# A change to a kernel

A Trainium2 kernel in raw Bass. Each change is traced through the code before it is run; then its result is given, and at the end why.

## The inputs

From the reference program:

~~~python
D_MODEL = 1024
BATCH = 1
SEQ = 128
DEPTH = 2
DEC_BATCH = 1
DEC_SEQ = 512
PAST_LEN = 128
GRID_W = 64
POS_BASE = 10000.0
N_EVEN = (DEPTH + 1) // 2
N_ODD = DEPTH // 2
N_DIR = 2
A_HEADS = 12
A_HEAD_DIM = 64
D_A = A_HEADS * A_HEAD_DIM
DECAY_LORA = 64
AAA_LORA = 64
GATE_LORA = 128
B_GROUPS = 4
B_GROUP_DIM = 64
D_B = B_GROUPS * B_GROUP_DIM
D_C = 512
CONV_WIDTH = 31
D_HEADS = 4
D_HEAD_DIM = 128
D_D = D_HEADS * D_HEAD_DIM
CHUNK = 128
N_EXPERTS = 16
D_EXPERT = 1024
EC_FACTOR = 2
RMS_EPS = 1e-6
LN_EPS = 1e-5
GN_EPS = 64e-5
kernel_name = 'hybrid_rwkv7_fnet_conformer_gmlp_ec_moe_diffusion_step'
~~~

The reference program's inputs, by name, type and shape:

~~~text
x_prompt: float32 [1, 128, 1024]
x_sample: float32 [1, 512, 1024]
state_wkv: float32 [1, 1, 2, 12, 64, 64]
c: float32 [1, 1024]
c_ctx: float32 [1024]
mod_w: float32 [2, 1024, 6144]
mod_b: float32 [2, 6144]
norm_mix: float32 [2, 1024]
norm_ffn: float32 [2, 1024]
final_norm: float32 [1024]
ev_w_in: float32 [1, 1024, 2560]
ev_w_out: float32 [1, 1024, 1024]
ev_mu_rkv: float32 [1, 3, 768]
ev_mu_wag: float32 [1, 3, 1024]
ev_w0: float32 [1, 2, 768]
ev_w1: float32 [1, 2, 1024, 64]
ev_w2: float32 [1, 2, 64, 768]
ev_a0: float32 [1, 2, 768]
ev_a1: float32 [1, 2, 1024, 64]
ev_a2: float32 [1, 2, 64, 768]
ev_g1: float32 [1, 1024, 128]
ev_g2: float32 [1, 128, 768]
ev_k_k: float32 [1, 768]
ev_k_a: float32 [1, 768]
ev_r_k: float32 [1, 12, 64]
ev_gn_w: float32 [1, 768]
ev_gn_b: float32 [1, 768]
od_w_in: float32 [1, 1024, 2048]
od_w_out: float32 [1, 1024, 1024]
od_conv_w: float32 [1, 31, 512]
od_conv_b: float32 [1, 512]
od_cln_g: float32 [1, 512]
od_cln_b: float32 [1, 512]
od_vln_g: float32 [1, 512]
od_vln_b: float32 [1, 512]
od_w_s: float32 [1, 4, 128, 128]
od_b_s: float32 [1, 4, 128]
moe_router: float32 [2, 1024, 16]
moe_router_b: float32 [2, 16]
moe_w_gate: float32 [2, 16, 1024, 1024]
moe_w_up: float32 [2, 16, 1024, 1024]
moe_w_down: float32 [2, 16, 1024, 1024]
~~~

## The kernel

This version passes the check below. Parts that the changes do not touch are left out, as marked.

~~~python
from contextlib import ExitStack, contextmanager
import numpy as np
import concourse.bass as bass
from concourse import mybir
ALU = mybir.AluOpType
ACT = mybir.ActivationFunctionType
AX = mybir.AxisListType
F32 = mybir.dt.float32
F32R = mybir.dt.float32r
U8 = mybir.dt.uint8
U32 = mybir.dt.uint32
P = 128
D = 1024
KC = D // P
NS, NP = 512, 128
T = NS + NP
# ... lines 17 to 21 left out
E = 16
CAPS, CAPP = 2 * NS // E, 2 * NP // E
CAP = CAPS + CAPP
# ... lines 25 to 49 left out
def build(nc, t):
    ctx = ExitStack()
    with ctx:
# ... lines 53 to 56 left out
        def sem(name):
            if name.startswith(("slab", "act_done", "dve_done", "pool_done", "sp_done", "pe_done", "swdma")):
                if name not in lasting:
                    lasting[name] = ctx.enter_context(nc.semaphore(name))
                return lasting[name]
            if name not in passing:
                passing[name] = scope[-1].enter_context(nc.semaphore(name))
            return passing[name]
# ... lines 65 to 83 left out
        work = {}
        ps = ctx.enter_context(nc.psum_tensor("ps", [P, 8, 512], F32))
        psf = ps[:, :, :].rearrange("p b n -> p (b n)")
        def pair(q):
            return psf[:, q * 1024:q * 1024 + T]
# ... lines 89 to 95 left out
        def sum_x(pe, k, q=3):
            pe.wait_ge(sem("xsq_ready"), 4).then_inc(sem("xsq_ready"), -4)
            for a, b in ((0, NS), (NS, T)):
                for i in range(4):
                    last = pe.matmul(pair(q)[32 * i:32 * i + 32, a:b], mean1024[:, 0:32], h[:, i, a:b], start=k == 0, stop=k == 1, tile_position=(0, 32 * i))
# ... lines 101 to 104 left out
        def copy_sums(act, q=3):
            act.wait_ge(sem("xsums_ready"), 1).then_inc(sem("xsums_ready"), -1)
            act.activation(h[:, 4], pair(q), ACT.Copy).then_inc(sem("xsums_copied"), 1)
# ... lines 108 to 112 left out
        def keep_busy(pe, bank, n):
            for _ in range(n):
                pe.matmul(ps[:, bank, 0:P], ident, ident, start=True, stop=True)
        def V(name, a=0, b=None):
            lo, hi = VEC[name]
            return vec[:, lo + a:(lo + b) if b is not None else hi]
        def C(name):
            lo, hi = CST[name]
            return cst[:, lo:hi] if hi <= NKEEP else work["tables"][:, lo - NKEEP:hi - NKEEP]
        class Carve:
            def __init__(self, at=0):
                self.at = at
                self.area, self.size = work["area"], work["size"]
# ... lines 126 to 135 left out
        ident = C("ident")
        for name in [f"slab{n}" for n in range(8)] + ["slab_free"] + ["act_done", "dve_done", "pool_done", "sp_done", "pe_done"]:
            sem(name)
        act_done, dve_done, pool_done, sp_done = (sem(e + "_done") for e in ("act", "dve", "pool", "sp"))
        @contextmanager
        def mixer_memory(layer):
            with ExitStack() as mem:
                mix = mem.enter_context(nc.sbuf_tensor(f"mix_{layer}", [P, KC, T], F32))
                lora = mem.enter_context(nc.sbuf_tensor(f"lora_{layer}", [P, 3, T], F32))
                tables = mem.enter_context(nc.sbuf_tensor(f"tables_{layer}", [P, NCST - NKEEP], F32))
                m8 = mem.enter_context(nc.sbuf_tensor(f"m8_{layer}", [P, LEVELS, 2, 2 * HD], U8))
                size = 32416
                area = mem.enter_context(nc.sbuf_tensor(f"wk_{layer}", [P, size], F32))
# ... lines 149 to 166 stand in the diff
                tile("val", [CAP, E + 2])
                work.update(area=work["raw"][:, RAW - 1:].rearrange("p a c n -> p (a c n)"), size=4 * D)
                yield
                work.clear()
        def root_rates(act, q=3):
# ... lines 172 to 175 left out
        def spread_rates(pe):
            pe.wait_ge(sem("rate_ready"), 1).then_inc(sem("rate_ready"), -1)
            for tt in range(NT):
                last = pe.matmul(pair(0)[:, tt * P:(tt + 1) * P], bcast(tokstat[:, 1, tt], 1, P), ident, start=True, stop=True)
            last.then_inc(sem("spread"), 1)
        def scale_x(dve, l, n):
            dve.wait_ge(sem("spread"), 1).then_inc(sem("spread"), -1)
            def prompt(c):
                dve.wait_ge(sem("scaled_d"), 1).then_inc(sem("scaled_d"), -1)
                dve.tensor_scalar(h[:, c, NS:T], h[:, c, NS:T], gain[:, 2 * l + n, c, 1:2], mod[:, l, 3 * n, c, 1:2], ALU.mult, ALU.add).then_inc(sem("h_prompt"), 1)
# ... lines 186 to 191 left out
        def shift_x(act, l, n):
            for c in range(KC):
                act.wait_ge(sem("scaled"), 1).then_inc(sem("scaled"), -1)
                act.activation(h[:, c, 0:NS], h[:, c, 0:NS], ACT.Identity, scale=gain[:, 2 * l + n, c, 0:1], bias=mod[:, l, 3 * n, c, 0:1]).then_inc(sem("h_sample"), 1)
        def norm(l, n, prefetch=None):
            with stage() as block:
                @block.scalar
                def _(act):
                    root_rates(act)
                    if n is not None:
# ... lines 202 to 208 left out
                def _(dve):
                    token_rates(dve)
                    if n is not None:
                        scale_x(dve, l, n)
                        dve.wait_ge(sem("h_prompt"), KC).then_inc(sem("h_prompt"), -KC)
                    else:
                        dve.wait_ge(sem("spread"), 1).then_inc(sem("spread"), -1)
# ... lines 216 to 218 left out
                def _(sp):
                    if n is None:
# ... lines 221 to 239 left out
        RING, PARTS, EARLY, HERE, BESIDE = 3, 12, 2, 12, 6
# ... lines 241 to 246 left out
        def load_mods(sp, n):
            sp.wait_ge(sem("slab_free"), 1).then_inc(sem("slab_free"), -1)
            l, part, k = n // 12, n // 2 % 6, n % 2
            sp.dma_start(mod_ring()[:, n % RING], t["mod_w"][l, k * 512:(k + 1) * 512, part * D:(part + 1) * D].rearrange("(c p) n -> p c n", p=P)).then_inc(sem(f"slab{n % RING}"), 16)
        def mod_slab(pe, n):
            k, i = n % 2, n // 2 - (EARLY if n >= 2 * EARLY else 0)
            first, final = n in (0, 2 * EARLY), n in (2 * EARLY - 1, 2 * PARTS - 1)
            if n == 2 * EARLY:
                pe.wait_ge(sem("mod_read"), 1).then_inc(sem("mod_read"), -1)
            pe.wait_ge(sem(f"slab{n % RING}"), 16).then_inc(sem(f"slab{n % RING}"), -16)
# ... lines 257 to 260 left out
            last.then_inc(sem("slab_free"), 1)
# ... lines 262 to 269 left out
        def copy_rows(act):
            act.wait_ge(sem("rows_ready"), 1).then_inc(sem("rows_ready"), -1)
            act.activation(mod_rows(), psf[:, 6 * 512:8 * 512], ACT.Copy).then_inc(sem("rows_copied"), 1)
        def take_mods(dve, a, b, bank=6):
# ... lines 274 to 277 left out
            for i in range(b - a):
                dve.tensor_tensor(out[:, i], got[:, i], bcast(bias[:, i], 2, 2), ALU.add).then_inc(dve_done, 1)
# ... lines 280 to 282 left out
        def take_gain(dve, l, n):
            part, g = ((1, "norm_mix"), (4, "norm_ffn"))[n]
            dve.scalar_tensor_tensor(gain[:, 2 * l + n], mod[:, l, part], 1.0,
                                        bcast(V(g, 8 * l, 8 * l + 8), 2, 2), ALU.add, ALU.mult).then_inc(dve_done, 1)
            dve.wait_ge(dve_done, 1).then_inc(dve_done, -1)
        def opening():
# ... lines 289 to 293 left out
            th = cv(KC, 2)
# ... lines 295 to 307 left out
            with stage() as block:
                @block.sync
                def _(sp):
                    sp.sem_inc(sem("slab_free"), RING)
                    sp.dma_start(vec[:, :], t["vec"]).then_inc(sem("vec_in"), 16)
                    sp.dma_start(cst[:, :], t["cst"][:, 0:NKEEP]).then_inc(sem("const_in"), 16)
                    sp.dma_start(work["tables"][:, :], t["cst"][:, NKEEP:]).then_inc(sem("const_in"), 16)
# ... lines 315 to 334 left out
                def _(pool):
                    pool.memset(mean1024[:, :], 1.0 / D).then_inc(pool_done, 1)
# ... lines 337 to 346 left out
                    for c in range(KC):
                        g = x[:, c, 0:NS].rearrange("p (r w) -> p r w", w=64)
                        pos = bcast(row[:, c], 2, 64) if c < 4 else bcast(col[:, c - 4], 1, 8)
                        pool.tensor_tensor(g, g, pos, ALU.add).then_inc(pool_done, 1)
# ... lines 351 to 354 left out
                    pool.tensor_copy(work["m8"][:, :, :, :].rearrange("p l z n -> p (l z n)"), m32).then_inc(pool_done, 1)
# ... lines 356 to 422 left out
                def _(act):
# ... lines 424 to 428 left out
                    act.activation(th, V("cond").rearrange("p (c r) -> p c r", r=2), ACT.Tanh, scale=0.5).then_inc(act_done, 1)
# ... lines 430 to 436 left out
                    for c in range(KC):
                        act.wait_ge(sem("scaled"), 1).then_inc(sem("scaled"), -1)
                        act.activation(h[:, c, 0:NS], h[:, c, 0:NS], ACT.Identity, scale=gain[:, 0, c, 0:1], bias=mod[:, 0, 0, c, 0:1]).then_inc(act_done, 1)
                        done("h_sample", "h_mixed")
                    act.wait_ge(sem("u_ready"), 1).then_inc(sem("u_ready"), -1)
                    for m in range(2):
                        act.activation(ufeat[:, m], pair(1 + m), ACT.Copy).then_inc(act_done, 1)
                    act.wait_ge(act_done, 2).then_inc(act_done, -2)
                    act.sem_inc(sem("u_sbuf"), 1)
                    for tt in range(NT):
                        act.wait_ge(sem("utok_ready"), 1).then_inc(sem("utok_ready"), -1)
                        act.activation(utok[:, tt].rearrange("p m k n -> p (m k n)"), ps[:, tt % 2], ACT.Copy).then_inc(sem("utok_copied"), 1)
                    for m in range(2):
                        act.wait_ge(sem("fourier_ready"), 1).then_inc(sem("fourier_ready"), -1)
                        act.activation(mix[:, HP + m], pair(1 + m), ACT.Copy).then_inc(sem("fourier_read"), 1)
                    for s in range(3):
                        act.wait_ge(sem("lora_ready"), 1).then_inc(sem("lora_ready"), -1)
                        act.activation(lora[:, s], pair(s), ACT.Copy if s == 1 else ACT.Tanh, scale=(1.0, 1.0, 0.5)[s]).then_inc(act_done, 1)
# ... lines 455 to 481 left out
                    dve.wait_ge(sem("th"), 1).then_inc(sem("th"), -1)
# ... lines 483 to 491 left out
                    dve.wait_ge(sem("spread"), 1).then_inc(sem("spread"), -1)
# ... lines 493 to 515 left out
        def even_heads():
# ... lines 517 to 547 left out
            raw, shf, rkv, kk = x[:, 0:2], x[:, 2:4], x[:, 4:7], x[:, 7]
# ... lines 549 to 561 left out
            CORNERS = ((0, 2, 0), (2, NT, 1))
# ... lines 563 to 571 left out
            with stage() as block:
# ... lines 573 to 592 left out
                    sp.wait_ge(sem("slab_free"), RING).then_inc(sem("slab_free"), -RING)
# ... lines 594 to 620 left out
                def _(pe):
                    HALF = ((0, HD), (HD, P))
# ... lines 623 to 676 left out
                    def heads(following):
# ... lines 678 to 718 left out
                        def correct(q):
# ... lines 720 to 723 left out
                            if q < NT:
                                for k, (lo, hi) in enumerate(HALF):
                                    to, te = HALF[1 - k]
                                    pe.matmul(ps[to:te, zb, 0:4 * HD].rearrange("p (u n) -> p u n", u=4), eye64[lo:hi],
                                              mat[lo:hi, g, :, :, 0, lo:hi].rearrange("p z h n -> p (z h) n"), start=True, stop=True)
                            for z in range(2):
                                for hh in range(2):
# ... lines 731 to 733 left out
                                    for k, (lo, hi) in enumerate(HALF):
                                        if q >= NZ - NT and k == z:
                                            continue
                                        to, te = HALF[1 - k] if q >= NT else (lo, hi)
                                        lhs, rhs = (invT(g, z, hh, lo, hi), yw[lo:hi, g, z, hh]) if q >= NT else (mat[lo:hi, g, z, hh, 0, lo:hi], eye64[lo:hi])
                                        last = pe.matmul(ps[to:te, zb + 1, slotN(z, hh):slotN(z, hh) + HD], lhs, rhs, start=True, stop=True)
                            last.then_inc(sem("z_ready"), 1)
                        def middle(u):
# ... lines 742 to 744 left out
                            for z in range(2):
                                for hh in range(2):
                                    for k, (lo, hi) in enumerate(HALF):
                                        to, te = HALF[1 - k]
# ... lines 749 to 751 left out
                        def corner_middle(u):
# ... lines 753 to 755 left out
                            for hh in range(2):
                                for z, (lo, hi) in enumerate(HALF):
                                    to, te = HALF[1 - z]
                                    last = pe.matmul(ps[lo:hi, 2 + u % 2, hh * HD:(hh + 1) * HD], mat[lo:hi, g, z, hh, 0, to:te], inv(g, z, hh, lo, hi), start=True, stop=True)
                            last.then_inc(sem("yw_ready"), 1)
                        def corner(g):
                            upto("yw_copied", NZ - NT + g + 1)
                            first, end, bank = CORNERS[g >= CORNERS[1][0]]
# ... lines 764 to 1031 left out
                def _(pool):
# ... lines 1033 to 1036 left out
                    with pool.Fori(0, HP) as i:
                        for s in (K, Q, VV):
                            src, out = raw[:, place[s]], shf[:, place[s]]
# ... lines 1040 to 1055 left out
                def _(dve):
# ... lines 1057 to 1082 left out
                    def shift(s):
                        src, out = raw[:, place[s]], shf[:, place[s]]
# ... lines 1085 to 1198 left out
                    def heads(i, following):
# ... lines 1200 to 1224 left out
                        def advance(j):
# ... lines 1226 to 1228 left out
                            dve.tensor_tensor(stmp[:, 0:2], ps[:, 4, 0:2 * P].rearrange("p (u n) -> p u n", u=2), cells_of(s0f, j), ALU.add).then_inc(dve_done, 1)
# ... lines 1230 to 1296 left out
        def out_proj(l):
            with stage() as block:
# ... lines 1299 to 1302 left out
                def _(pe):
                    for m in range(KC):
                        if m < 2:
                            last = out_chunk(pe, m, HP - 1, False, True)
                        else:
                            if m % 2 == 0:
                                pe.wait_ge(sem(f"slab{m // 2}"), 16).then_inc(sem(f"slab{m // 2}"), -16)
# ... lines 1310 to 1326 left out
                def _(dve):
                    dve.wait_ge(sem("x_back"), 16).then_inc(sem("x_back"), -16)
                    for m in range(KC):
                        dve.wait_ge(sem("out_ready"), 1).then_inc(sem("out_ready"), -1)
                        for r, a, b in SEGS:
                            dve.scalar_tensor_tensor(x[:, m, a:b], pair(OUT_AT[m])[:, a:b], mod[:, l, 2, m, r:r + 1], x[:, m, a:b], ALU.mult, ALU.add).then_inc(dve_done, 1)
# ... lines 1333 to 1335 left out
        def norm_route(l, prefetch):
            idx, val, pick, hrow = work["idx"], work["val"], work["pick"], work["rows"]
# ... lines 1338 to 1348 left out
            with stage() as block:
# ... lines 1350 to 1362 left out
                def _(pool):
                    pool.memset(zero, 0.0).then_inc(pool_done, 1)
                    pool.memset(idx[:, E:], 0).then_inc(pool_done, 1)
                    pool.memset(val[:, E:], 0.0).then_inc(pool_done, 1)
# ... lines 1367 to 1372 left out
                def _(pe):
# ... lines 1374 to 1390 left out
                    def turn_h(n):
                        if n >= 4:
                            pe.wait_ge(sem("hrow_read"), 1).then_inc(sem("hrow_read"), -1)
                        for k in range(4):
                            tt, c = n // 2, 4 * (n % 2) + k
                            last = pe.transpose(ps[:, n % 4, k * P:(k + 1) * P], h[:, c, tt * P:(tt + 1) * P], ident)
# ... lines 1397 to 1401 left out
                    for tt in range(ST):
                        pe.transpose(ps[0:E, 5, tt * P:(tt + 1) * P], aff[:, tt], ident)
                    pe.matmul(ps[32:32 + E, 6, 0:P], aff[:, ST], ident, start=True, stop=True, tile_position=(0, 32)).then_inc(sem("affT_ready"), 1)
# ... lines 1405 to 1408 left out
                    for k in range(2):
                        pe.transpose(ps[0:CAPS, 4, k * E:(k + 1) * E], vi[0:E, k], ident[0:E, 0:E])
                        last = pe.matmul(ps[CAPS:CAP, 4, k * E:(k + 1) * E], vi[32:32 + E, k, 0:CAPP], ident[32:32 + E, 32:32 + E], start=True, stop=True, tile_position=(32, 64))
                    last.then_inc(sem("chosen_ready"), 1)
                @block.scalar
                def _(act):
# ... lines 1415 to 1417 left out
                    act.activation(part, pair(1), ACT.Copy).then_inc(sem("part_copied"), 1)
                    for n in range(10):
                        act.wait_ge(sem("htok_ready"), 1).then_inc(sem("htok_ready"), -1)
                        act.activation(hrow[:, n // 2, 512 * (n % 2):512 * (n % 2) + 512], ps[:, n % 4], ACT.Copy).then_inc(act_done, 1)
# ... lines 1422 to 1428 left out
                def _(dve):
# ... lines 1430 to 1436 left out
                    dve.tensor_tensor(lg, ps[:, 4, 0:NT * E].rearrange("p (t e) -> p t e", t=NT), bcast(br, 1, NT), ALU.add).then_inc(dve_done, 1)
# ... lines 1438 to 1440 left out
                    dve.tensor_tensor(lg, lg, bcast(mx, 2, E), ALU.subtract).then_inc(sem("lg_ready"), 1)
                    dve.wait_ge(sem("exp_done"), 1).then_inc(sem("exp_done"), -1)
                    dve.tensor_reduce(mx, aff, AX.X, ALU.add).then_inc(dve_done, 1)
# ... lines 1444 to 1446 left out
                    dve.tensor_tensor(aff, aff, bcast(mx, 2, E), ALU.mult).then_inc(sem("aff_ready"), 1)
                    dve.wait_ge(sem("left_ready"), 1).then_inc(sem("left_ready"), -1)
                    dve.wait_ge(sem("affT_ready"), 1).then_inc(sem("affT_ready"), -1)
                    dve.tensor_copy(left[0:E], ps[0:E, 5]).then_inc(dve_done, 1)
                    dve.tensor_copy(left[32:32 + E, 0:NP], ps[32:32 + E, 6, 0:P]).then_inc(dve_done, 1)
                    done(2)
                    for n in range(CAPS // 8):
                        top = 48 if n < CAPP // 8 else E
                        at = slice(8 * n, 8 * n + 8)
# ... lines 1456 to 1458 left out
                        if n < CAPS // 8 - 1:
# ... lines 1460 to 1462 left out
                    dve.tensor_copy(vi[0:E, 0], pick[0:E]).then_inc(dve_done, 1)
                    dve.tensor_scalar(vi[32:32 + E, 0, 0:CAPP], pick[32:32 + E, 0:CAPP], float(NS), None, ALU.add).then_inc(dve_done, 1)
# ... lines 1465 to 1467 left out
                    dve.tensor_copy(idx[:, 0:E], ps[0:CAP, 4, 0:E]).then_inc(dve_done, 1)
                    dve.tensor_scalar(val[:, 0:E], ps[0:CAP, 4, E:2 * E], 0.5, None, ALU.mult).then_inc(dve_done, 1)
                    done(2)
        def load_raw(sp, l, i, n):
            name, ee = (("moe_w_gate", 0), ("moe_w_up", 0), ("moe_w_gate", 1), ("moe_w_up", 1), ("moe_w_down", 0), ("moe_w_down", 1))[n // 2]
            w = t[name][l].rearrange("(q e) (k c p) n -> q e k p c n", e=2, k=2, p=P)
# ... lines 1474 to 1497 stand in the diff
                            load_raw(sp, l, i, n)
                        for n in range(RAW):
                            sp.wait_ge(sem("slab_free"), 1).then_inc(sem("slab_free"), -1)
                            load_raw(sp, l, i + 1, n)
# ... lines 1502 to 1508 stand in the diff
                @block.gpsimd
                def _(pool):
                    fetched = [l * (E // 2 + 1) * 16] * 2
                    added = l * E * 16
                    def fetch(ee, e):
                        pool.indirect_dma_start(xtok[:, ee], None, t["hrow"][:, :], bass.IndirectOffsetOnAxis(idx[:, e:e + 1], 0)).then_inc(sem(f"swdma_x{ee}"), 16)
                    def here(ee):
                        fetched[ee] += 16
                        pool.wait_ge(sem(f"swdma_x{ee}"), fetched[ee])
                        pool.sem_inc(sem(f"xtok{ee}"), 1)
# ... lines 1519 to 1525 left out
                    for i in range(E // 2):
                        for ee in range(2):
                            pool.wait_ge(sem(f"xtok{ee}_free"), 1).then_inc(sem(f"xtok{ee}_free"), -1)
                            fetch(ee, 2 * i + 2 + ee)
                            here(ee)
                        for ee in range(2):
                            pool.wait_ge(sem(f"ys{ee}_ready"), 1).then_inc(sem(f"ys{ee}_ready"), -1)
                            e = 2 * i + ee
                            pool.indirect_dma_start(t["ysum"][:, :], bass.IndirectOffsetOnAxis(idx[:, e:e + 1], 0), ys[:, ee], None,
                                                    compute_op=ALU.add).then_inc(sem("swdma_y"), 16)
                            added += 16
                            pool.wait_ge(sem("swdma_y"), added)
                            pool.sem_inc(sem(f"ys{ee}_free"), 1)
                    pool.sem_inc(sem("all_added"), 1)
                    pool.wait_ge(sem("xtok0_free"), 1).then_inc(sem("xtok0_free"), -1)
                    pool.wait_ge(sem("xtok1"), 1).then_inc(sem("xtok1"), -1)
                    pool.wait_ge(sem("ys0_free"), 1).then_inc(sem("ys0_free"), -1)
# ... lines 1543 to 1592 stand in the diff
                    keep_busy(pe, 0, 46)
                    for m in range(KC):
                        if m % 2 == 0:
                            pe.wait_ge(sem(f"total{m // 2}"), 16).then_inc(sem(f"total{m // 2}"), -16)
                        if m >= 3:
                            pe.wait_ge(sem("sum_read"), 1).then_inc(sem("sum_read"), -1)
                        for tt in range(NT):
                            last = pe.transpose(pair(m % 3)[:, tt * P:(tt + 1) * P], total[:, tt, m * P:(m + 1) * P], ident)
                        last.then_inc(sem("sum_ready"), 1)
                        if m == KC - 2:
                            sum_x(pe, 0)
                    pe.wait_ge(sem("sum_read"), 3).then_inc(sem("sum_read"), -3)
                    keep_busy(pe, 0, 6)
                    sum_x(pe, 1)
# ... lines 1607 to 1702 stand in the diff
                            dve.scalar_tensor_tensor(x[:, m, a:b], pair(m % 3)[:, a:b], mod[:, l, 5, m, r:r + 1], x[:, m, a:b], ALU.mult, ALU.add).then_inc(dve_done, 1)
                        dve.wait_ge(dve_done, 2).then_inc(dve_done, -2)
                        dve.sem_inc(sem("sum_read"), 1)
                        dve.sem_inc(sem("x_ready"), 1)
        def load_odd(sp):
            for q in (1, 0, 3, 2):
                sp.dma_start(odd_weights()[:, q], t["od_w_in"][:, q * 512:(q + 1) * 512].rearrange("(c p) n -> p c n", p=P)).then_inc(sem(f"slab{4 + q}"), 16)
        def odd_weights():
            return Carve(4 * T)(4, KC, 512)
        def odd_mixer():
            PADW = 15
            W = T + 4 * PADW
            WO = W - 2 * PADW
            OFF = NS + 2 * PADW
            mix = work["mix"]
# ... lines 1718 to 1728 left out
            th = cv(2, T)
# ... lines 1730 to 1732 left out
            half = cv(2, 4)
            rp = root
            tho = th
# ... lines 1736 to 1742 left out
            with stage() as block:
# ... lines 1744 to 1752 left out
                def _(pe):
# ... lines 1754 to 1761 left out
                    def tile(m, by, ready):
                        q = take(by)
                        for a, b in both:
                            for c in range(KC):
                                last = pe.matmul(place(q)[:, a:b], win[:, m // 4, c, m % 4 * P:(m % 4 + 1) * P], h[:, c, a:b], start=c == 0, stop=c == KC - 1)
                        last.then_inc(sem(ready), 1)
                    def mean(c, src, tag):
                        pe.wait_ge(sem(tag + "_in"), 1).then_inc(sem(tag + "_in"), -1)
                        for (a, b), s in zip(both, src):
# ... lines 1771 to 1775 left out
                    def turn_v(tts):
                        q = take("act")
                        for k, tt in enumerate(tts):
                            for c in range(4):
                                last = pe.transpose(ps[:, 2 * turned(q) + k, c * P:(c + 1) * P], vn[:, c, tt * P:(tt + 1) * P], ident)
# ... lines 1781 to 1791 left out
                    first = take("act"), take("act")
# ... lines 1793 to 1875 left out
                def _(act):
                    def tanh_b(c):
# ... lines 1878 to 1880 left out
                        act.activation(th[:, c % 2], place((0, 1, 0, 1)[c]), ACT.Tanh, scale=0.5).then_inc(act_done, 1)
# ... lines 1882 to 1926 left out
                    for c in range(4):
                        act.wait_ge(sem("v_scaled"), 1).then_inc(sem("v_scaled"), -1)
                        act.activation(vn[:, c], vn[:, c], ACT.Identity, scale=V("vln_g", c, c + 1), bias=V("vln_b", c, c + 1)).then_inc(act_done, 1)
# ... lines 1930 to 1932 left out
                    for k, tts in enumerate(((0, 1), (2, 3), (4,))):
                        act.wait_ge(sem("vtok_ready"), 1).then_inc(sem("vtok_ready"), -1)
                        act.activation(vtok[:, tts[0]:tts[-1] + 1], ps[:, 2 * turned(k):2 * turned(k) + len(tts)], ACT.Copy).then_inc(act_done, 1)
# ... lines 1936 to 1942 left out
                    for c in range(4):
                        act.wait_ge(sem("c_scaled"), 1).then_inc(sem("c_scaled"), -1)
                        act.activation(acc[:, c], acc[:, c], ACT.Identity, scale=half[:, 0, c:c + 1], bias=half[:, 1, c:c + 1]).then_inc(act_done, 1)
# ... lines 1946 to 1948 left out
                        for (a, b), s in zip(both, seg(acc[:, c], OFF)):
                            act.activation(tho[:, c % 2, a:b], s, ACT.Tanh).then_inc(act_done, 1)
# ... lines 1951 to 1962 left out
                def _(dve):
# ... lines 1964 to 1966 left out
                    dve.tensor_scalar(half[:, 0], V("cln_g"), 0.5, None, ALU.mult).then_inc(dve_done, 1)
                    dve.tensor_scalar(half[:, 1], V("cln_b"), 0.5, None, ALU.mult).then_inc(dve_done, 1)
# ... lines 1969 to 1972 left out
                    def prep(c):
# ... lines 1974 to 1977 left out
                        for (a, b), s in zip(both, seg(xp[:, c, PADW:W - PADW], OFF)):
                            dve.scalar_tensor_tensor(s, th[:, c % 2, a:b], 1.0, place((2, 0, 1, 2)[c])[:, a:b], ALU.add, ALU.mult).then_inc(dve_done, 1)
# ... lines 1980 to 1982 left out
                    def taps(c, first, last):
                        for k in range(first, last):
                            src = xp[:, c, k:k + WO]
                            to = acc[:, c] if k % 2 == 0 else acc2
                            if k >= 2:
                                dve.wait_ge(sem("tap"), 1).then_inc(sem("tap"), -1)
                            if k == 0:
                                dve.tensor_scalar(to, src, cw[:, c, 0:1], V("conv_b", c, c + 1), ALU.mult, ALU.add).then_inc(sem("tap"), 1)
# ... lines 1991 to 2011 left out
                    def scale(dst, tag, c):
# ... lines 2013 to 2116 left out
def kernel(**inputs):
# ... lines 2118 to 2150 left out
    t["hrow"] = nc.dram_tensor("hrow", (T, D), F32).ap()
# ... lines 2152 to 2158 left out
~~~

## The check

Each version is built for the chip and then run in the instruction-level simulator with its race detector on. The run must end, and the outputs must be finite and agree with the reference within bounds. A version can fail by a data race, a semaphore race, a deadlock, NaN or inf, wrong values, a read of memory that it has not written, or a refusal by the build. The simulator fills memory that was never written with NaN and refuses most reads of bytes that still belong to an earlier tile.

## Change 1, to the kernel above

~~~diff
--- before.py
+++ after.py
@@ -149,18 +149,15 @@
                 work.update(area=area, size=size, mix=mix, lora=lora, tables=tables, m8=m8)
                 yield
                 work.clear()
-        PIECES = 48
-        RAW, SPLIT, AHEAD = 4, 8, 4
+        RAW = 6
         @contextmanager
         def expert_memory(layer):
             with ExitStack() as mem:
                 def tile(name, shape, dt=F32):
                     work[name] = mem.enter_context(nc.sbuf_tensor(f"{name}_{layer}", shape, dt))
                 tile("raw", [P, RAW, 4, D])
-                tile("wh", [P, SPLIT, D], F32R)
-                tile("wl", [P, SPLIT, D], F32R)
-                tile("xs0", [P, 2, KC, CAP], F32R)
-                tile("xs1", [P, 2, KC, CAP], F32R)
+                tile("xs0", [P, KC, CAPS + 32])
+                tile("xs1", [P, KC, CAPS + 32])
                 tile("rows", [P, NT, D])
                 tile("idx", [CAP, E + 2], U32)
                 tile("pick", [48, CAPS], U32)
@@ -1474,24 +1471,35 @@
             src = w[i, ee, n % 2] if isinstance(i, int) else w[bass.ds(i, 1), ee, n % 2].rearrange("a p c n -> p (a c) n")
             sp.dma_start(work["raw"][:, n % RAW], src).then_inc(sem(f"slab{n % RAW}"), 16)
         def experts(l):
-            raw, wh, wl, xs0, xs1, rows, idx, val = (work[k] for k in (
-                "raw", "wh", "wl", "xs0", "xs1", "rows", "idx", "val"))
+            raw, xs0, xs1, rows, idx, val = (work[k] for k in ("raw", "xs0", "xs1", "rows", "idx", "val"))
+            NSP = 512 + 256
             ys = rows[0:CAP, 0:2]
             hf = h[:, :, :].rearrange("p c n -> p (c n)")
-            hid = hf[0:CAP, 0:D]
-            th = hf[0:CAP, D:2 * D]
+            hid = hf[:, 0:NSP]
+            th = hf[:, D:D + NSP]
             xtok = hf[0:CAP, 2 * D:4 * D].rearrange("p (e n) -> p e n", e=2)
-            half = hf[0:CAP, 4 * D:4 * D + 2]
+            half = hf[:, 4 * D:4 * D + 4].rearrange("p (e s) -> p e s", s=2)
+            vals = hf[:, 4 * D + 4:4 * D + 4 + 2 * (E + 2)].rearrange("p (e s) -> p e s", s=2)
             total = rows
             XS = (xs0, xs1)
+            GATE, UP, DOWN = range(3)
+            MATRICES = ((GATE, 0), (UP, 0), (GATE, 1), (UP, 1), (DOWN, 0), (DOWN, 1))
+            def bank_of(kind, ee):
+                return 4 * ee + (0 if kind == GATE else 2)
             def across(b):
                 return ps[:, b:b + 2].rearrange("p b (c s) -> p (b c) s", c=4)[:, :, 0:CAP]
+            def spread(b):
+                return psf[:, b * 512:b * 512 + NSP]
+            def turned_hid(b):
+                return ps[:, b].rearrange("p (j h t) -> p j h t", j=4, h=2), ps[:, b + 1, 0:256].rearrange("p (k g t) -> p k g t", k=2, g=4)
+            def hid_slots(xs):
+                return xs[:, :, 0:CAPS].rearrange("p (h j) t -> p j h t", h=2), xs[:, :, CAPS:].rearrange("p (g k) t -> p k g t", g=4)
             with stage() as block:
                 @block.sync
                 def _(sp):
                     sp.wait_ge(sem("first_rows"), 1).then_inc(sem("first_rows"), -1)
-                    for n in range(RAW - 1, RAW):
-                        load_raw(sp, l, 0, n)
+                    load_raw(sp, l, 0, RAW - 1)
+                    sp.wait_ge(sem("slab_free"), 1).then_inc(sem("slab_free"), -1)
                     with sp.Fori(0, E // 2 - 1) as i:
                         for n in range(RAW, 12):
                             sp.wait_ge(sem("slab_free"), 1).then_inc(sem("slab_free"), -1)
@@ -1502,7 +1510,7 @@
                     for n in range(RAW, 12):
                         sp.wait_ge(sem("slab_free"), 1).then_inc(sem("slab_free"), -1)
                         load_raw(sp, l, E // 2 - 1, n)
-                    sp.wait_ge(sem("slab_free"), RAW).then_inc(sem("slab_free"), -RAW)
+                    sp.wait_ge(sem("slab_free"), RAW - 1).then_inc(sem("slab_free"), 1 - RAW)
                     sp.wait_ge(sem("all_added"), 1).then_inc(sem("all_added"), -1)
                     for q in range(4):
                         sp.dma_start(total[:, :, q * 256:(q + 1) * 256], t["ysum"].rearrange("(t p) n -> p t n", p=P)[:, :, q * 256:(q + 1) * 256]).then_inc(sem(f"total{q}"), 16)
@@ -1543,50 +1551,62 @@
                     pool.wait_ge(sem("ys1_free"), 1).then_inc(sem("ys1_free"), -1)
                 @block.tensor
                 def _(pe):
-                    NH = ((0, 512), (512, D))
-                    def piece(n, lhs, b0):
-                        c, s = n % KC, n % SPLIT
-                        pe.wait_ge(sem("low_ready"), 1).then_inc(sem("low_ready"), -1)
-                        if n % 4 == 3:
-                            pe.sem_inc(sem("slab_free"), 1)
-                        for xk, w in ((0, wh), (0, wl), (1, wh)):
-                            for k, (a, b) in enumerate(NH):
-                                last = pe.matmul(ps[0:CAP, b0 + k], lhs[:, xk, c, :], w[:, s, a:b],
-                                                start=c == 0 and xk == 0 and w is wh, stop=c == KC - 1 and xk == 1)
-                                if (c, xk, k) == (0, 0, 0) and w is wh:
-                                    last.then_inc(sem("split_free"), 1)
-                        last.then_inc(sem("split_free" if c < KC - 1 else "acc_ready"), 1)
-                    def turn(b, src):
+                    def slab_in(m, k):
+                        pe.wait_ge(sem(f"slab{(2 * m + k) % RAW}"), 16).then_inc(sem(f"slab{(2 * m + k) % RAW}"), -16)
+                    def samples(m, c):
+                        kind, ee = MATRICES[m]
+                        for to in (0, 64):
+                            last = pe.matmul(ps[to:to + CAPS, bank_of(kind, ee)], XS[ee][:, c, 0:CAPS], raw[:, (2 * m + c // 4) % RAW, c % 4, 8 * to:8 * to + 512],
+                                             start=c == 0, stop=c == KC - 1, tile_position=(0, to))
+                            if c == 0 and to == 0 and m % 2 == 0:
+                                last.then_inc(sem("slab_free"), 1)
+                        return last
+                    def prompts(m, c):
+                        kind, ee = MATRICES[m]
+                        for to in range(0, P, 32):
+                            last = pe.matmul(ps[to:to + 32, bank_of(kind, ee) + 1, 0:256], XS[ee][:, c, CAPS:], raw[:, (2 * m + c // 4) % RAW, c % 4, 8 * to:8 * to + 256],
+                                             start=c == 0, stop=c == KC - 1, tile_position=(0, to))
+                            if c == 0 and to == 0 and m % 2 == 1:
+                                last.then_inc(sem("slab_free"), 1)
+                        return last
+                    def matrix(m, between=None):
+                        first, second = (samples, prompts) if m % 2 == 0 else (prompts, samples)
                         for c in range(KC):
-                            last = pe.transpose(ps[:, b + c // 4, (c % 4) * P:(c % 4) * P + CAP], src[:, c * P:(c + 1) * P], ident[0:CAP, 0:CAP])
-                        return last
+                            if c % 4 == 0:
+                                slab_in(m, c // 4)
+                            first(m, c)
+                        if between:
+                            between()
+                        for c in range(KC):
+                            last = second(m, c)
+                            if c == 3:
+                                last.then_inc(sem("slab_free"), 1)
+                        last.then_inc(sem("acc_ready"), 1)
                     def turn_xs(ee):
                         pe.wait_ge(sem(f"xtok{ee}"), 1).then_inc(sem(f"xtok{ee}"), -1)
-                        turn(4 * ee, xtok[:, ee]).then_inc(sem("xs_turned"), 1)
-                    pe.sem_inc(sem("split_free"), SPLIT - 1)
+                        for c in range(KC):
+                            last = pe.transpose(ps[:, 4 * ee + c // 4, (c % 4) * P:(c % 4) * P + CAP], xtok[:, ee, c * P:(c + 1) * P], ident[0:CAP, 0:CAP])
+                        last.then_inc(sem("xs_turned"), 1)
+                    def turn_hid(ee):
+                        pe.wait_ge(sem("hid_ready"), 1).then_inc(sem("hid_ready"), -1)
+                        for k in range(NSP // P):
+                            last = pe.transpose(ps[:, 4 * ee + k // 4, (k % 4) * P:(k % 4 + 1) * P], hid[:, k * P:(k + 1) * P], ident)
+                        last.then_inc(sem("hid_turned"), 2)
                     keep_busy(pe, 7, 18)
                     turn_xs(0)
                     with pe.Fori(0, E // 2) as i:
-                        for n in range(PIECES):
-                            ee = (0, 0, 1, 1, 0, 1)[n // KC]
-                            if n == 0:
-                                pe.wait_ge(sem("xs_ready"), 1).then_inc(sem("xs_ready"), -1)
-                            if n == 2:
-                                turn_xs(1)
-                            if n == 8:
-                                pe.wait_ge(sem("y0_read"), 1).then_inc(sem("y0_read"), -1)
-                            if n == 16:
-                                pe.wait_ge(sem("xs_ready"), 1).then_inc(sem("xs_ready"), -1)
-                            if n == 24:
-                                pe.wait_ge(sem("y1_read"), 1).then_inc(sem("y1_read"), -1)
-                            if n in (22, 36):
-                                pe.wait_ge(sem("hid_ready"), 1).then_inc(sem("hid_ready"), -1)
-                                turn(0 if n == 22 else 4, hid).then_inc(sem("hid_turned"), 1)
-                            if n in (32, 40):
-                                pe.wait_ge(sem("hT_ready"), 1).then_inc(sem("hT_ready"), -1)
-                            if n == 41:
-                                turn_xs(0)
-                            piece(n, XS[ee], (0, 2, 4, 6, 2, 6)[n // KC])
+                        pe.wait_ge(sem("xs_ready"), 1).then_inc(sem("xs_ready"), -1)
+                        matrix(0, lambda: turn_xs(1))
+                        pe.wait_ge(sem("y0_read"), 1).then_inc(sem("y0_read"), -1)
+                        matrix(1)
+                        pe.wait_ge(sem("xs_ready"), 1).then_inc(sem("xs_ready"), -1)
+                        matrix(2, lambda: turn_hid(0))
+                        pe.wait_ge(sem("y1_read"), 1).then_inc(sem("y1_read"), -1)
+                        matrix(3)
+                        pe.wait_ge(sem("hT_ready"), 2).then_inc(sem("hT_ready"), -2)
+                        matrix(4, lambda: turn_hid(1))
+                        pe.wait_ge(sem("hT_ready"), 2).then_inc(sem("hT_ready"), -2)
+                        matrix(5, lambda: turn_xs(0))
                     pe.wait_ge(sem("xs_ready"), 1).then_inc(sem("xs_ready"), -1)
                     pe.wait_ge(sem("y0_read"), 1).then_inc(sem("y0_read"), -1)
                     pe.wait_ge(sem("y1_read"), 1).then_inc(sem("y1_read"), -1)
@@ -1607,96 +1627,74 @@
                     turn_sums(pe)
                 @block.scalar
                 def _(act):
-                    def high(n):
-                        if n % 4 == 0:
-                            act.wait_ge(sem(f"slab{n // 4 % RAW}"), 16).then_inc(sem(f"slab{n // 4 % RAW}"), -16)
-                        act.wait_ge(sem("split_free"), 1).then_inc(sem("split_free"), -1)
-                        act.activation(wh[:, n % SPLIT], raw[:, n // 4 % RAW, n % 4], ACT.Copy).then_inc(sem("high_ready"), 1)
-                    def high_xs(ee):
+                    def copy_xs(ee):
                         act.wait_ge(sem("xs_turned"), 1).then_inc(sem("xs_turned"), -1)
                         act.sem_inc(sem(f"xtok{ee}_free"), 1)
-                        act.activation(XS[ee][:, 0], across(4 * ee), ACT.Copy).then_inc(sem("xs_high"), 1)
+                        act.activation(XS[ee][:, :, 0:CAP], across(4 * ee), ACT.Copy).then_inc(sem("xs_ready"), 1)
                     def take_y(ee):
                         act.wait_ge(sem("acc_ready"), 1).then_inc(sem("acc_ready"), -1)
                         act.wait_ge(sem(f"ys{ee}_free"), 1).then_inc(sem(f"ys{ee}_free"), -1)
-                        act.activation(ys[:, ee], ps[0:CAP, 2 + 4 * ee:4 + 4 * ee].rearrange("p b n -> p (b n)"), ACT.Copy).then_inc(act_done, 1)
-                        act.wait_ge(act_done, 1).then_inc(act_done, -1)
+                        for q in range(2):
+                            act.activation(ys[0:CAPS, ee, 512 * q:512 * q + 512], ps[64 * q:64 * q + CAPS, bank_of(DOWN, ee)], ACT.Copy).then_inc(act_done, 1)
+                        for q in range(4):
+                            act.activation(ys[CAPS:CAP, ee, 256 * q:256 * q + 256], ps[32 * q:32 * q + CAPP, bank_of(DOWN, ee) + 1, 0:256], ACT.Copy).then_inc(act_done, 1)
+                        act.wait_ge(act_done, 6).then_inc(act_done, -6)
                         act.sem_inc(sem(f"ys{ee}_ready"), 1)
                         act.sem_inc(sem(f"y{ee}_read"), 1)
+                    def tanh_gate(ee):
+                        act.wait_ge(sem("acc_ready"), 2).then_inc(sem("acc_ready"), -2)
+                        act.activation(th, spread(bank_of(GATE, ee)), ACT.Tanh, scale=0.5).then_inc(sem("tanh_ready"), 1)
+                    def copy_hid(ee):
+                        act.wait_ge(sem("hid_turned"), 1).then_inc(sem("hid_turned"), -1)
+                        act.activation(hid_slots(XS[ee])[0], turned_hid(4 * ee)[0], ACT.Copy).then_inc(sem("hT_ready"), 1)
                     def two_experts(first):
-                        for n in range(PIECES):
-                            if not first or n >= AHEAD:
-                                high(n)
-                            if n == 7 and not first:
-                                take_y(1)
-                            if n == 10:
-                                high_xs(1)
-                            if n in (23, 39):
-                                ee = n // 39
-                                act.wait_ge(sem("acc_ready"), 2).then_inc(sem("acc_ready"), -2)
-                                act.activation(th, ps[0:CAP, 4 * ee:4 * ee + 2].rearrange("p b n -> p (b n)"), ACT.Tanh, scale=0.5).then_inc(sem("tanh_ready"), 1)
-                            if n in (30, 43):
-                                ee = n // 43
-                                act.wait_ge(sem("hid_turned"), 1).then_inc(sem("hid_turned"), -1)
-                                act.sem_inc(sem("hid_free"), 1)
-                                act.activation(XS[ee][:, 0], across(4 * ee), ACT.Copy).then_inc(sem("hT_high"), 1)
+                        if not first:
+                            take_y(1)
+                        copy_xs(1)
+                        for ee in range(2):
+                            tanh_gate(ee)
+                            copy_hid(ee)
                         take_y(0)
-                        high_xs(0)
-                    for n in range(AHEAD):
-                        high(n)
-                    high_xs(0)
+                        copy_xs(0)
+                    act.wait_ge(sem("pads_zero"), 1).then_inc(sem("pads_zero"), -1)
+                    copy_xs(0)
                     act.sem_inc(sem("y0_read"), 1)
                     act.sem_inc(sem("y1_read"), 1)
                     two_experts(True)
                     with act.Fori(0, E // 2 - 1) as i:
                         two_experts(False)
                     take_y(1)
-                    act.wait_ge(sem("split_free"), SPLIT - 1).then_inc(sem("split_free"), 1 - SPLIT)
                     for m in range(KC):
                         square_x(act, m)
                     copy_sums(act)
                 @block.vector
                 def _(dve):
-                    def low_xs(ee):
-                        dve.wait_ge(sem("xs_high"), 1).then_inc(sem("xs_high"), -1)
-                        dve.tensor_tensor(XS[ee][:, 1], across(4 * ee), XS[ee][:, 0].bitcast(F32), ALU.subtract).then_inc(sem("xs_ready"), 1)
-                    def low(n):
-                        dve.wait_ge(sem("high_ready"), 1).then_inc(sem("high_ready"), -1)
-                        dve.tensor_tensor(wl[:, n % SPLIT], raw[:, n // 4 % RAW, n % 4], wh[:, n % SPLIT].bitcast(F32), ALU.subtract).then_inc(sem("low_ready"), 1)
-                    def two_experts(first, i):
-                        for n in range(PIECES):
-                            if not first or n >= AHEAD:
-                                low(n)
-                            if n == 10:
-                                low_xs(1)
-                            if n == 16:
-                                dve.tensor_copy(half, val[:, slice(0, 2) if first else bass.ds(2 * i + 2, 2)]).then_inc(dve_done, 1)
-                                dve.wait_ge(dve_done, 1).then_inc(dve_done, -1)
-                            if n in (23, 39):
-                                ee = n // 39
-                                dve.wait_ge(sem("tanh_ready"), 1).then_inc(sem("tanh_ready"), -1)
-                                if ee:
-                                    dve.wait_ge(sem("hid_free"), 1).then_inc(sem("hid_free"), -1)
-                                g = ps[0:CAP, 4 * ee:4 * ee + 2].rearrange("p b n -> p (b n)")
-                                u = ps[0:CAP, 4 * ee + 2:4 * ee + 4].rearrange("p b n -> p (b n)")
-                                dve.scalar_tensor_tensor(th, th, 1.0, g, ALU.add, ALU.mult).then_inc(dve_done, 1)
-                                dve.wait_ge(dve_done, 1).then_inc(dve_done, -1)
-                                dve.scalar_tensor_tensor(hid, th, half[:, ee:ee + 1], u, ALU.mult, ALU.mult).then_inc(dve_done, 1)
-                                dve.wait_ge(dve_done, 1).then_inc(dve_done, -1)
-                                dve.sem_inc(sem("hid_ready"), 1)
-                            if n in (30, 43):
-                                ee = n // 43
-                                dve.wait_ge(sem("hT_high"), 1).then_inc(sem("hT_high"), -1)
-                                dve.tensor_tensor(XS[ee][:, 1], across(4 * ee), XS[ee][:, 0].bitcast(F32), ALU.subtract).then_inc(sem("hT_ready"), 1)
-                                if ee:
-                                    dve.wait_ge(sem("hid_free"), 1).then_inc(sem("hid_free"), -1)
-                        low_xs(0)
-                    for n in range(AHEAD):
-                        low(n)
-                    low_xs(0)
-                    two_experts(True, 0)
+                    def two_experts(which):
+                        dve.tensor_copy(half, vals[:, which]).then_inc(dve_done, 1)
+                        dve.wait_ge(dve_done, 1).then_inc(dve_done, -1)
+                        for ee in range(2):
+                            dve.wait_ge(sem("tanh_ready"), 1).then_inc(sem("tanh_ready"), -1)
+                            dve.scalar_tensor_tensor(th, th, 1.0, spread(bank_of(GATE, ee)), ALU.add, ALU.mult).then_inc(dve_done, 1)
+                            dve.wait_ge(dve_done, 1).then_inc(dve_done, -1)
+                            for k, (a, b) in enumerate(((0, 512), (512, NSP))):
+                                dve.scalar_tensor_tensor(hid[:, a:b], th[:, a:b], half[:, ee, k:k + 1], spread(bank_of(UP, ee))[:, a:b], ALU.mult, ALU.mult).then_inc(dve_done, 1)
+                            dve.wait_ge(dve_done, 2).then_inc(dve_done, -2)
+                            dve.sem_inc(sem("hid_ready"), 1)
+                            dve.wait_ge(sem("hid_turned"), 1).then_inc(sem("hid_turned"), -1)
+                            dve.tensor_copy(hid_slots(XS[ee])[1], turned_hid(4 * ee)[1]).then_inc(sem("hT_ready"), 1)
+                    dve.memset(vals, 0.0).then_inc(dve_done, 1)
+                    for xs in XS:
+                        dve.memset(xs[:, :, CAPS:], 0.0).then_inc(dve_done, 1)
+                    dve.wait_ge(dve_done, 3).then_inc(dve_done, -3)
+                    dve.sem_inc(sem("pads_zero"), 1)
+                    for q in range(2):
+                        dve.tensor_copy(vals[64 * q:64 * q + CAPS, :, 0], val[0:CAPS]).then_inc(dve_done, 1)
+                    for q in range(4):
+                        dve.tensor_copy(vals[32 * q:32 * q + CAPP, :, 1], val[CAPS:CAP]).then_inc(dve_done, 1)
+                    dve.wait_ge(dve_done, 6).then_inc(dve_done, -6)
+                    two_experts(slice(0, 2))
                     with dve.Fori(0, E // 2 - 1) as i:
-                        two_experts(False, i)
+                        two_experts(bass.ds(2 * i + 2, 2))
                     for m in range(KC):
                         dve.wait_ge(sem("sum_ready"), 1).then_inc(sem("sum_ready"), -1)
                         for r, a, b in SEGS:
~~~

### Trace

**1. Hunks in order.**
- Constants: PIECES, SPLIT and AHEAD go, and RAW becomes 6. `wh` and `wl` go. `xs0`/`xs1` become [128, 8, 96] F32.
- `experts` views: `hid` and `th` are 768 columns on 128 partitions. `vals`, `bank_of`, `spread`, `turned_hid` and `hid_slots` are new.
- SP: one load (slab 5), one extra `slab_free` wait, and a final wait of 5.
- PE: per-matrix column-tiled fp32 matmuls, `turn_hid` with `then_inc(sem("hid_turned"), 2)`, and `hT_ready` waited at 2.
- ACT: `copy_xs`, a six-piece `take_y`, `tanh_gate`, `copy_hid`, and a `pads_zero` wait.
- DVE: fills `vals` and the pads, forms `hid`, and copies the prompt half of the turned `hid`.

**2. Space and bounds.** `raw` grows by 32 KiB. `wh` and `wl` free 64 KiB, and each `xs` falls from 5120 to 3072 bytes, so the total shrinks. `vals` ends at column 4096+4+36 = 4136 of 5120. `area` is `raw[:, 5:]`, still 4·D. Slab semaphores 0..5 exist among the eight.

**3. Do the slab tokens balance?** Each matrix gives one `slab_free` on its very first matmul and one at c==3 of the second pass, so 12 per trip and 96 in all. SP takes 1 + 7·12 + 6 + 5 = 96. In the first trip the m=0 token is empty and the extra wait eats it. The next token, at c==3 of matrix 0's second pass, frees slab 0, and load n=6 goes to slot 0. The start of m=1 frees slab 1. In a middle trip the start of m=0 frees slab 11, which lets the next slab 5 into slot 5. The Trainium skill's TensorEngine page states that matmuls start and complete in program order, so the first matmul of matrix m proves that slab 2m-1 is read. The prefetch of slabs 0..4 is in left-out lines. The printed counts close.

**4. Are the matmuls legal, and do the groups keep their sums?** Samples write partitions 0:64 and 64:128 of one bank, 512 columns each, from `raw` columns 0 and 512. Prompts write four 32-partition quadrants of the next bank, 256 columns each, with `8 * to` = 0, 256, 512, 768. Two open groups in one bank lie in different quadrants, and the PSUM page says that the bits are cleared per bank × quadrant. The tile positions match the output partitions. This closes.

**5. Is every operand written before use?** `spread` reads 768 columns on 128 partitions, and all of them are written by the two passes. The pad columns 80:96 of `xs` come from `dve.memset(xs[:, :, CAPS:], 0.0)`, ordered by `pads_zero`. `vals` is cleared first, waited on at 3, then filled. Pad rows give gate 0 and half 0, so the turned pads are again 0 for the next pair.

**6. Is the transposed layout right?** For k=0..3, column h·64+t holds dimension 512h+128k+p, so the chunk is 4h+k, which is `(h j)`. For k=4,5 the dimension is 256g+128k'+p, so the chunk is 2g+k', which is `(g k)`. `MATRICES` agrees with the order in `load_raw`. The values agree.

**7. PSUM banks over a trip.** `turn_xs(1)` writes 4,5 after the previous `hT_ready` of 2. Matrix 1 writes 2,3 after `y0_read`. `turn_hid(0)` writes 0,1 after `hid_ready`, when the gate and up reads are finished. Matrix 4 writes 2,3, already read. `turn_hid(1)` writes 4,5 after its own `hid_ready`. Matrix 5 writes 6,7. In the hid copies ACT reads bank 4ee and DVE reads bank 4ee+1, which are separate banks. No collision is seen.

**8. `th` and `hid` reuse.** ACT rewrites `th` for ee=1 only after `copy_hid(0)`, whose wait is meant to follow DVE's `hid_ready`. DVE rewrites `hid` after its own `hid_turned` wait. Both depend on `hid_turned` meaning what it should.

**9. Does `hid_turned` keep its two consumers apart?** The producer is `last.then_inc(sem("hid_turned"), 2)`. ACT does `act.wait_ge(sem("hid_turned"), 1).then_inc(sem("hid_turned"), -1)`, and DVE does the same on the same semaphore. Value by hand in trip 0, ee=0: PE makes it 2. ACT passes and leaves 1. DVE should pass and leave 0.
Can ACT reach its ee=1 wait before DVE has taken its token? After `copy_hid(0)` ACT runs `tanh_gate(1)`, which waits for `acc_ready` at 2, from matrices 2 and 3. Matrix 3 waits only for `y1_read` and its slabs. The PE wait that covers DVE's copy, `pe.wait_ge(sem("hT_ready"), 2)`, comes after matrix 3. So no chain runs from DVE's decrement for ee=0 to ACT's second wait.
With DVE late, the value is still 1, ACT's ee=1 wait is met by the ee=0 increment, and `copy_hid(1)` reads bank 4 before `turn_hid(1)` wrote it.

**10. The other direction and the first pair of waits.** DVE's second wait follows `tanh_ready` for ee=1, hence ACT's first take, so that side is ordered. Across trips, PE's second `hT_ready` of 2 comes before matrix 5, and ACT passes `take_y(1)` for matrix 5 before its next take, which closes as well. Even within ee=0, ACT's decrement is not ordered with DVE's wait on the same count. The old code had one waiting engine for each of `hid_turned`, `hT_high` and `hT_ready`.

**11. Is a stall possible?** In ordinary timing DVE sits at its wait when PE adds 2, so both engines pass soon and `hT_ready` reaches 2. `y0_read` has 1+8 increments against 8+1 waits. No cycle of waits appears.

**12. Remaining places.** `take_y` has six pieces, and its wait is for 6. It moves PSUM starts 0, 32, 64, 96 to SBUF starts 0 and 64. The skill overview says that compute semaphores increment by 1, and a completion step of 2 is unusual. No printed line shows a build refusal of it.

**13. Weighing.** Banks, slabs, layout and initialisation close. What stays open is `hid_turned`, where two engines wait and decrement one semaphore with no order between them, and ACT's second wait can be met by the increment meant for DVE. Values would probably come out right in usual timing, but a race detector that looks at ordering should report the semaphore first. A refusal over the increment of 2 is a lesser risk. The forecast is a semaphore race on `hid_turned`.

Verdict before the run: it fails with a semaphore race (chance of passing: 27 in 100).

### Result

The version failed with a semaphore race.

~~~text
SemaphoreRace: Activation (I-11746) waits for semaphore $125 hid_turned >= 1 but is not ordered after DVE (I-11858) (decremented it to 0), which can make it false again: on hardware the wait may pass before that, after it, or never.
~~~

## Trying a fix

Steps 9 and 10 found this fault. Activation (I-11746) waits for `hid_turned` >= 1, and DVE (I-11858) takes the same count to 0, unordered with that wait. Each consumer needs its own semaphore, raised by PE; `hT_ready` has one waiting engine and stays.

~~~diff
--- before.py
+++ after.py
@@ -1592,5 +1592,7 @@
                         for k in range(NSP // P):
                             last = pe.transpose(ps[:, 4 * ee + k // 4, (k % 4) * P:(k % 4 + 1) * P], hid[:, k * P:(k + 1) * P], ident)
-                        last.then_inc(sem("hid_turned"), 2)
+                            if k == 3:
+                                last.then_inc(sem("hid_turned"), 1)
+                        last.then_inc(sem("hid_prompt_turned"), 1)
                     keep_busy(pe, 7, 18)
                     turn_xs(0)
@@ -1681,5 +1683,5 @@
                             dve.wait_ge(dve_done, 2).then_inc(dve_done, -2)
                             dve.sem_inc(sem("hid_ready"), 1)
-                            dve.wait_ge(sem("hid_turned"), 1).then_inc(sem("hid_turned"), -1)
+                            dve.wait_ge(sem("hid_prompt_turned"), 1).then_inc(sem("hid_prompt_turned"), -1)
                             dve.tensor_copy(hid_slots(XS[ee])[1], turned_hid(4 * ee)[1]).then_inc(sem("hT_ready"), 1)
                     dve.memset(vals, 0.0).then_inc(dve_done, 1)
~~~

ACT alone now takes the count raised at k == 3, when bank 4ee is complete. DVE alone takes the count raised by the last transpose, which completes bank 4ee+1 and the reads of `hid`. Both semaphores get 16 increments and 16 decrements. ACT may read bank 4ee while PE writes bank 4ee+1, which is a separate bank. One more semaphore is needed, but the change dropped several. A hidden second fault in the tiled matmuls or the slab counts is the main risk. Chance of passing: 81 in 100.

The patched version passed the check.

The run confirms that nothing else in change 1 fails the check. The patched version was not run on a chip. The patch cures the fault: each engine is the only one to wait on and decrement its semaphore. It keeps the transposed layout and both copies, and its price is one more semaphore. ACT's copy may now start before the last two transposes.

## Why change 1 failed

The message gives the rule that decides the case: where another engine's decrement can make a wait false again, the two must be ordered. Here the wait is not ordered after the decrement, and nothing orders the decrement after the wait. The message gives no `ee`. Since DVE's take brought the count to 0, ACT had already taken its own token, so its wait for the next `ee` is the likely one.

Before the change, ACT alone waited on `hid_turned`, and DVE followed it through `hT_high`.

By the code, a chip could be harmed if DVE is late enough (not run). ACT takes DVE's token, copies bank 4 before `turn_hid(1)` and raises `hT_ready` to 2. PE then starts matrix 4 without DVE's half of `XS[0]` and stops in `turn_hid(1)` at `hid_ready`, while DVE waits at 0 for ever. In usual timing both takes are long past and the values come out right.

The trace in hindsight. The forecast was right, by the right cause. Step 9 decided it, by following ACT to its next wait through `acc_ready` alone.

Step 11 is false in "No cycle of waits appears". On step 9's own schedule the count is 0 after ACT's second take, DVE waits on `hid_turned`, and PE waits in `turn_hid(1)` for a `hid_ready` that DVE has yet to give.

Step 12's doubt over the increment of 2 is settled: the build accepted it, since the run reached the race detector. The patched version drops that increment. It keeps the lines that steps 2 to 7 examine, and its pass agrees with their closings apart from `turn_hid`'s increments. Step 3 left the prefetch of slabs 0 to 4 to left-out lines.

To carry over. When one producer's semaphore gains a second waiting engine that also decrements it, check that each engine's next wait is ordered after the other engine's last decrement. If no chain does that, one engine can take the other's token, however the increment is sized.
